# A change to a kernel

A Trainium2 kernel in raw Bass. Each change is traced through the code before it is run; then its result is given, and at the end why.

## The inputs

From the reference program:

~~~python
D_MODEL = 1024
BATCH = 1
SEQ = 256
DEPTH = 2
CONV_DIM = 512
CONV_WIDTH = 3
NSA_HEADS = 8
NSA_GROUPS = 2
HEADS_PER_GROUP = NSA_HEADS // NSA_GROUPS
HEAD_DIM = 64
ROT_DIM = HEAD_DIM // 4
ROPE_THETA = 500000.0
CMP_BLOCK = 32
CMP_STRIDE = 16
CMP_HIDDEN = 256
SLC_BLOCK = 64
N_SELECT = 16
WINDOW = 512
MEM_LEN = 256
MEM_HEADS = 4
MEM_HEAD_DIM = 128
D_FF = 2816
Q_BLOCK = 128
EPS = 1e-6
NEG = -1e30
BIG = 1e30
SPLIT_SIZES = (CONV_DIM, CONV_DIM, CONV_DIM, NSA_HEADS * HEAD_DIM, 6 * NSA_GROUPS * HEAD_DIM, 3 * NSA_HEADS, MEM_HEADS * MEM_HEAD_DIM, 3 * D_MODEL)
MIX_IN = 3 * CONV_DIM + NSA_HEADS * HEAD_DIM + 6 * NSA_GROUPS * HEAD_DIM + 3 * NSA_HEADS + MEM_HEADS * MEM_HEAD_DIM + 3 * D_MODEL
RMS_EPS = 1e-6
SSD_HEAD_DIM = 64
SSD_D_INNER = D_MODEL
SSD_HEADS = SSD_D_INNER // SSD_HEAD_DIM
SSD_GROUPS = 4
SSD_D_STATE = 128
SSD_CONV = 4
SSD_CHUNK = 256
SSD_CONV_DIM = SSD_D_INNER + 2 * SSD_GROUPS * SSD_D_STATE
DIL_HEAD_DIM = 64
DIL_HEADS_PER_GROUP = 8
def setup_inputs(seed=0):
    out = dict(first_inputs(seed))
    for name, value in second_inputs(seed + 1).items():
        if name != "x":
            out[name + "_2"] = value
    return out
def setup_inputs(seed=0):
    import zlib
    import numpy as np
    out = dict(_drawn_inputs(seed))
    spreads = {}
    factors = {'mem_norm': 6.194,
     'cmp_pos_k': 8.0,
     'cmp_k_b1': 31.362,
     'cmp_v_b1': 8.0,
     'even_conv_b_2': 8.0,
     'even_ssd_norm_w_2': 2.826,
     'even_q_norm_2': 8.0,
     'even_k_norm_2': 8.0,
     'odd_norm_w_2': 8.0,
     'odd_q_norm_2': 8.0,
     'odd_k_norm_2': 8.0}
    for name, (base, spread) in spreads.items():
        noise = np.random.default_rng([zlib.crc32(name.encode()), seed]).standard_normal(out[name].shape)
        drawn = base * np.exp(spread * noise) if base else spread * noise
        out[name] = jnp.asarray(drawn.astype(out[name].dtype))
    for name, factor in factors.items():
        out[name] = (out[name] * factor).astype(out[name].dtype)
    return out
~~~

## The kernel

This version passes the check below. Parts that the changes do not touch are left out, as marked.

~~~python
from contextlib import ExitStack
import concourse.bass as bass
import numpy as np
from concourse import mybir
F32 = mybir.dt.float32
F32R = mybir.dt.float32r
I32 = mybir.dt.int32
ALU = mybir.AluOpType
ACT = mybir.ActivationFunctionType
AX = mybir.AxisListType
P = 128
SEQ, NT = 256, 2
# ... lines 13 to 17 left out
HD = 64
# ... lines 19 to 23 left out
SSD_H, DIL_H, MOBA_H = 16, 24, 16
# ... lines 25 to 28 left out
CHUNK, SLOTS = 3072, 4
# ... lines 30 to 43 left out
AT_OUT = AT_BRANCH + BRANCH_CHUNKS
AT_FFN2 = AT_OUT + OUT_CHUNKS
LAYER_CHUNKS = AT_FFN2 + FFN_CHUNKS
EVEN_IN, EVEN_OUT = 22, 4
ODD_B, ODD_A, ODD_OUT = 8, 3, 3
AT_EA = DEPTH * LAYER_CHUNKS
AT_EO = AT_EA + EVEN_IN
AT_OB = AT_EO + EVEN_OUT
AT_OA = AT_OB + ODD_B
AT_OO = AT_OA + ODD_A
CHUNKS = AT_OO + ODD_OUT
LAST_SLOT = (LAYER_CHUNKS - 1) % SLOTS
assert LAYER_CHUNKS % SLOTS == 0 and CHUNKS % SLOTS == 0
UNIT, HIGHS = CHUNK // 3, 6
AHEAD, AHEAD_2 = 2, 3
U_FFN1, U_A, U_B, U_GATE = (3 * at for at in (AT_FFN1, AT_A, AT_B, AT_GATE))
U_BRANCH, U_FFN2 = 3 * AT_BRANCH, 3 * AT_FFN2
U_EVEN, U_OB, U_OA = (3 * at for at in (AT_EA, AT_OB, AT_OA))
U_OUT, U_EO, U_OO = (3 * at for at in (AT_OUT, AT_EO, AT_OO))
N_OUT, N_EO, N_OO = KD, 12, 8
N_BRANCH = 12
N_FFN, N_A, N_B, N_GATE, N_OB, N_OA = 3 * FT, 24, 3, 24, 24, 8
EARLY_GATES = 4
AB_UNITS = [*range(U_A, U_A + N_A), *range(U_B, U_B + N_B)]
GATE_UNITS = [*range(U_GATE, U_GATE + N_GATE)]
BRANCH_UNITS = [*range(U_BRANCH, U_BRANCH + N_BRANCH)]
OUT_UNITS = [*range(U_OUT, U_OUT + N_OUT)]
LAYER_SPLIT = [*range(U_FFN1, U_FFN1 + N_FFN), *AB_UNITS, *GATE_UNITS, *BRANCH_UNITS, *OUT_UNITS,
               *range(U_FFN2, U_FFN2 + N_FFN)]
def even_order():
    def block(c):
        return [("eb", c, j) for j in range(4)]
    def tiles(kind, some):
# ... lines 77 to 85 stand in the diff
TAIL_SPLIT = [*range(U_EVEN, U_EVEN + N_EVEN), *range(U_EO, U_EO + N_EO), *range(U_OB, U_OB + N_OB),
              *range(U_OA, U_OA + N_OA), *range(U_OO, U_OO + N_OO)]
TAIL_OB = N_EVEN + N_EO
EO_ORDER = [8, 9, 10, *range(8), 11]
EO_PARTS = {8: 0, 9: 1, 10: 2, 11: 7}
MERGED_GROUPS = [(0, 4), (4, 6), (6, 8)]
Q_TURNS, K_TURNS = ((0,), (1, 2), (3,), (4, 5)), ((6,), (7, 8), (9,), (10, 11))
assert 3 * LAYER_CHUNKS % HIGHS == 0 and U_B % HIGHS <= HIGHS - N_B
PLACES = 4
def place(u):
    for kind, first, n in (("gate", U_GATE, N_GATE), ("branch", U_BRANCH, N_BRANCH)):
        if first <= u < first + n:
            return kind, (u - first) % PLACES
    if U_OUT <= u < U_OUT + N_OUT:
        return "out", u - U_OUT
    if U_EO <= u < U_EO + N_EO:
        return ("ring", u - U_EO - 4) if 4 <= u - U_EO < 7 else ("even_out", u - U_EO)
    if U_OO <= u < U_OO + N_OO:
        return ("ring", u - U_OO - 2) if u - U_OO >= 4 else ("odd_out", u - U_OO)
    return "ring", u % HIGHS
def held_before(u):
    kind, at = place(u)
    if kind == "out":
        return GATE_UNITS[-1] if at < 3 else BRANCH_UNITS[-1]
    if kind == "even_out":
        return U_EVEN if at < 2 else U_EVEN + N_EVEN - 1
    if kind == "odd_out":
        return U_OB + N_OB - 1
    return None
def occupants(units, before):
    last = {place(u): n for n, u in zip(range(-HIGHS, 0), before)}
    free_at = []
    for n, u in enumerate(units):
# ... lines 119 to 124 left out
LAYER_ROOM = occupants(LAYER_SPLIT, LAYER_SPLIT[-HIGHS:])
TAIL_ROOM = occupants(TAIL_SPLIT, LAYER_SPLIT[-HIGHS:])
BANKS = {"G": 2, "T": 2, "Y": 4}
FIRST_BANK = {"G": 0, "T": 2, "Y": 4}
# ... lines 129 to 135 left out
EVEN_UNITS = [("dil", h, 0) for h in range(8)]
ODD_UNITS = [("moba", p, 0) for p in range(MOBA_H // 2)]
Y_STEPS = (7, 8, 10, 12)
LAG = {"mix": 2, "dil": 2, "moba": 1}
SCORE_BUFFERS = 3
BRANCHES = {"nsa": 2, "mem": 1, "dil": 3, "moba": 2}
# ... lines 142 to 147 left out
class Jobs:
# ... lines 149 to 152 left out
    def add(self, ring, *name):
        at = FIRST_BANK[ring] + self.turn[ring] % BANKS[ring]
        self.turn[ring] += 1
        self.put(at, *name)
    def put(self, bank, *name):
        self.number[name] = (bank, self.count[bank])
        self.count[bank] += 1
# ... lines 160 to 163 left out
    def four(self, name):
        for j in range(4):
            self.add("Y", name, j)
    def attention(self, tag, units):
        lag = LAG[tag]
        for s in range(len(units) + lag + 1):
# ... lines 170 to 178 left out
            if s > lag and units[s - lag - 1][2] == 0:
                self.add("Y", "PV", tag, s - lag - 1)
# ... lines 181 to 185 left out
            self.add("T", "gT", i)
        self.four(("ffn_out", f))
def layer_jobs():
    j = Jobs()
    j.ffn(0)
    for h in range(4):
        j.add("G", "mk", h)
    j.norm("mix")
    for i in range(NT):
        j.add("Y", "mv", i)
    for kind, at in MIX_TILES:
        j.add("G", kind, at)
    for kind, at in ROPED:
        j.add("T", "rot", kind, at)
    for i in range(NT):
        j.add("Y", "tok", i)
    for c in range(2):
        j.add("G", "hid", c)
    for n in range(EARLY_GATES):
        j.add("G", "gate", *divmod(n, 3))
    for name in (("hidT", 0), ("hidT", 1), ("cmp_kv",), ("cmp_S", 0), ("cmp_S", 1), ("cmp_PT",)):
        j.add("T", *name)
    j.attention("mix", MIX_UNITS)
    for m in range(KD):
        for b in range(3):
            j.add("G", "branch", m, b)
    j.four("mixed")
    j.ffn(1)
    assert all(j.turn[r] % BANKS[r] == 0 for r in BANKS), j.turn
    return j
def tail_jobs():
    j = Jobs()
# ... lines 218 to 226 stand in the diff
        j.add("T", "xs", n)
    for n in range(12):
        j.add("T", "qkT", "dil", n)
    for g in range(4):
        j.add("G", "cb", g)
# ... lines 232 to 241 stand in the diff
    for n in range(4):
        j.add("T", "yT", n)
    j.four("even_out")
    j.norm("odd")
    for c in range(6):
        for i in range(NT):
            j.add("Y", "ob", c, i)
    for n in range(8):
        j.add("T", "qkT", "moba", n)
    for s in range(MOBA_H // 2):
        for b in range(2):
            j.add("G", "S", "moba", s, b)
            j.add("T", "PT", "moba", s, b)
        j.put(4 + s % 2, "og", s)
        j.put(6 + s % 2, "PV", "moba", s)
    j.four("odd_out")
    return j
FRONT = Jobs()
FRONT.norm("mem")
LAYER, TAIL = layer_jobs(), tail_jobs()
CONST = {
    "ident": P, "inv": 1, "causal": 384, "dil0": 384, "dil1": 384, "dil2": 384, "reach": 384,
    "cmp_add": 2 * NCMP, "cmp_one": 2 * NCMP, "upto": P, "ones": P, "rotate": P,
    "cos2": 2 * ROT, "sin2": 2 * ROT,
}
PARAM = {
    "g1": KD, "gm": KD, "g2": KD, "gmem": KD, "convw": CF * 3, "posk": 32, "posv": 32,
    "b1k": 2, "b1v": 2, "w2k": 2 * HD, "w2v": 2 * HD,
}
PARAM2 = {
    "ge": KD, "go": KD, "gssd": KD, "cw": 64, "cb": 16, "dtb": SSD_H, "alog": SSD_H, "dskip": SSD_H,
    "qn_dil": HD, "kn_dil": HD, "qn_moba": HD, "kn_moba": HD,
# ... lines 274 to 281 left out
def build(nc, weights, par, par2, const, posts, x_in, mem_in, pos_in, out):
    ctx = ExitStack()
    with ctx:
        def sb(name, shape, dt=F32):
            return ctx.enter_context(nc.sbuf_tensor(name, shape, dt))
        def sem(name):
            return ctx.enter_context(nc.semaphore(name))
# ... lines 289 to 296 left out
        class Job:
            def __init__(self, *name, plus=0):
                part = FRONT if name in FRONT.number else LAYER if name in LAYER.number else TAIL
                self.at, n = part.number[name]
                self.bank = psum[:, self.at, :]
                before = 0 if part is FRONT else lay[0] * LAYER.count[self.at] + FRONT.count[self.at]
                self.round = before + n + plus
                self.full, self.free = full[self.at], free[self.at]
            def wait_empty(self, eng):
                eng.wait_ge(self.free, self.round + 1)
            def wait_full(self, eng):
                eng.wait_ge(self.full, self.round + 1)
            def wait_emptied(self, eng):
                eng.wait_ge(self.free, self.round + 2)
# ... lines 311 to 313 left out
        class Split:
            def __init__(self, u, it=0):
                tail = u >= U_EVEN
                table, room = (TAIL_SPLIT, TAIL_ROOM) if tail else (LAYER_SPLIT, LAYER_ROOM)
                if not tail and u >= 3 * LAYER_CHUNKS:
                    n = len(LAYER_SPLIT) + table.index(u - 3 * LAYER_CHUNKS)
                    free_at = n - HIGHS + 1
# ... lines 321 to 328 left out
                self.room = before + (free_at + HIGHS)
# ... lines 330 to 334 left out
        def high_part(eng, u, it=0):
            unit = Split(u, it)
            eng.wait_ge(w_full[unit.slot], unit.arrived)
            eng.wait_ge(h_room, unit.room)
            eng.activation(unit.high, unit.raw, ACT.Copy).then_inc(h_ready, 1)
        def low_part(eng, u, it=0):
            unit = Split(u, it)
            eng.wait_ge(h_ready, unit.count)
            eng.tensor_tensor(unit.low, unit.raw, unit.high.bitcast(F32), ALU.subtract).then_inc(l_ready, 1)
# ... lines 344 to 430 left out
        V = r2.take(NT, DIL_H * HD)
# ... lines 432 to 437 left out
        Z = gpost
        egT = act[:, :, :, :].rearrange("p a b t -> p (a b) t")
# ... lines 440 to 451 left out
        H_ring = region_r[:, 0:HIGHS * UNIT]
        highs = [H_ring[:, s * UNIT:(s + 1) * UNIT] for s in range(HIGHS)]
# ... lines 454 to 550 left out
        def unit_base(tag):
            return {"mix": lay[0] * len(MIX_UNITS), "dil": DEPTH * len(MIX_UNITS),
                    "moba": DEPTH * len(MIX_UNITS) + len(EVEN_UNITS)}[tag]
        def prob_tiles(kind, s, b):
# ... lines 555 to 557 left out
            elif kind == "dil":
# ... lines 559 to 562 left out
        def scores_of(kind, s):
            n = s % SCORE_BUFFERS
            if kind == "dil":
# ... lines 566 to 575 left out
        def probs_of(kind, s):
            if kind == "mem":
                return [((0, SEQ), 0), ((SEQ, 2 * SEQ), 1)]
            if kind == "dil":
# ... lines 580 to 582 left out
        block = ctx.enter_context(nc.Block())
        @block.sync
# ... lines 585 to 608 left out
        @block.gpsimd
        def _(pool):
# ... lines 611 to 614 left out
            def lows(units):
                for u in units:
                    low_part(pool, u)
            lows(range(U_FFN1, U_FFN1 + AHEAD))
            def body():
                for j, slot in enumerate((0, 1, 0)):
                    norm_low(1 + j + 3 * lay[0])
                    if j == 2:
                        low_part(pool, U_FFN2 + AHEAD_2)
# ... lines 624 to 637 left out
        @block.tensor
        def _(pe):
            lay[0] = 0
            used = []
            def mm(bank, lhsT, rhs, start, stop, signal=None):
# ... lines 643 to 645 left out
                elif used:
                    ins.then_inc(used.pop(0), 1)
            def turn(bank, tile, signal=None):
# ... lines 649 to 651 left out
                elif used:
# ... lines 653 to 884 left out
            def mixer(k):
# ... lines 886 to 926 left out
                ws = [H_ring[:, U_B % HIGHS * UNIT:(U_B % HIGHS + N_B) * UNIT], ring_r[:, AT_B % SLOTS, :]]
# ... lines 928 to 1080 left out
            def heads_turned(tag, some, tiles):
                for n in some:
                    qk, f = divmod(2 * n, tiles)
                    job = Job("qkT", tag, n)
                    job.wait_empty(pe)
                    base = 4 if tag == "moba" else 0
                    pe.wait_ge(qk_ready, base + 2 * qk + 2)
                    for t in range(2):
                        for i in range(NT):
                            turn(job.bank[:, t * SEQ + i * P:t * SEQ + (i + 1) * P],
                                 QK[:, qk, i, (f + t) * P:(f + t + 1) * P], job.full if t and i else None)
# ... lines 1092 to 1101 left out
            def even_unit(*name):
                return U_EVEN + EVEN_AT[name]
            def even_tile(kind, t):
                u = even_unit(kind, t)
                split_feature(Job(kind, t), u)
                if u % 3 == 2 or u == last_even:
                    used.append(w_used[u // 3 % SLOTS])
            def even_block(c, weave=lambda j: None):
                token_block("eb", c, even_unit("eb", c, 0), last_even, weave)
            def first_rows(i, some):
                for kk in some:
                    u = even_unit("eb", 0, kk // 2)
                    unit, job = Split(u), Job("eb", 0, i)
# ... lines 1115 to 1130 left out
            for t in range(0, 5):
                even_tile("xbc", t)
            even_block(1)
            for t in range(5, 10):
                even_tile("xbc", t)
            even_block(2)
            for t in range(10, 16):
                even_tile("xbc", t)
            unit = Split(even_unit("dt"))
            pe.wait_ge(l_ready, unit.count)
            for i in range(NT):
                job = Job("dt", i)
                job.wait_empty(pe)
                for kk in range(KD):
                    products(job.bank[:, 0:SSD_H], [h[:, i, kk, :] for h in (hH, hL)],
                             [w[:, kk * SSD_H:(kk + 1) * SSD_H] for w in (unit.high, unit.low)],
                             kk == 0, kk == KD - 1, job.full if kk == KD - 1 else None)
            unit_used(even_unit("dt"), last_even)
            even_block(3)
            pe.wait_ge(conv_act, 16)
            for n in range(4):
                i, half = n // 2, n % 2
                job = Job("xs", n)
                job.wait_empty(pe)
                for kk in range(4):
                    turn(job.bank[:, kk * P:(kk + 1) * P], xbcT[:, 4 * half + kk, i * P:(i + 1) * P],
                         job.full if kk == 3 else None)
            def state_products(some):
                for g in some:
                    job = Job("cb", g)
                    job.wait_empty(pe)
                    b_, c_ = xbcT[:, 8 + g, :], xbcT[:, 12 + g, :]
                    mm(job.bank[:, 0:SEQ], b_[:, 0:P], c_, True, True)
                    mm(job.bank[:, SEQ:3 * P], b_[:, P:SEQ], c_[:, P:SEQ], True, True, job.full)
            even_block(4)
            state_products((0, 1))
            even_block(5)
# ... lines 1168 to 1175 stand in the diff
            a = dts[:, 7, :].rearrange("p (i h) -> p i h", i=NT)
            mm(job.bank[:, 0:SSD_H], C("upto"), a[:, 0, :], True, True)
            mm(job.bank[:, SSD_H:2 * SSD_H], C("ones"), a[:, 0, :], True, False)
            mm(job.bank[:, SSD_H:2 * SSD_H], C("upto"), a[:, 1, :], False, True, job.full)
            job.wait_emptied(pe)
            acs = dts[:, 2, :].rearrange("p (i h) -> p i h", i=NT)
            job = Job("acsT")
            job.wait_empty(pe)
# ... lines 1184 to 1205 stand in the diff
                    job.wait_empty(pe)
                    for hh in range(2):
                        h = 2 * n + hh
# ... lines 1209 to 1217 stand in the diff
                        h = 2 * (n - 1) + hh
                        e, cols = ebuf[:, (n - 1) % 2, hh, :], slice(h % 8 * HD, (h % 8 + 1) * HD)
                        j0, j1 = outs[h // 8], outs[2 + h // 8]
                        if h % 8 == 0:
                            j0.wait_empty(pe)
                            j1.wait_empty(pe)
                        last = h % 8 == 7
                        mm(j0.bank[:, cols], e[:, 0:P], xdt[:, 0, h * HD:(h + 1) * HD], True, True,
                           j0.full if last else None)
                        mm(j1.bank[:, cols], e[:, P:2 * P], xdt[:, 0, h * HD:(h + 1) * HD], True, False)
                        mm(j1.bank[:, cols], e[:, 2 * P:3 * P], xdt[:, 1, h * HD:(h + 1) * HD], False, True,
                           j1.full if last else None)
            all_emptied(pe, [("qkT", "dil", n) for n in range(12)])
            def head_tile(qk, tile, half):
                return QK[half * HD:(half + 1) * HD, qk, :, tile * P:(tile + 1) * P]
# ... lines 1233 to 1239 stand in the diff
                    job = Job("yT", 2 * i + half)
                    job.wait_empty(pe)
                    for kk in range(4):
                        f = 4 * half + kk
                        turn(job.bank[:, kk * P:(kk + 1) * P], ysb[:, i, f * P:(f + 1) * P],
                             job.full if kk == 3 else None)
            def even_rows(i, some):
                def split_done(n):
                    kk = EO_ORDER[n]
                    pe.wait_ge(eL_ready, EO_PARTS.get(kk, 3 + kk // 4) + 1)
                project_rows("even_out", U_EO, 12, lambda n: (evenH[:, EO_ORDER[n], :], evenL[:, EO_ORDER[n], :]),
                             split_done, i, some)
            states_turned(0)
            even_rows(0, range(3))
            states_turned(1)
            even_rows(0, range(3, 12))
            pe.wait_ge(eL_ready, len(EO_PARTS) + 4)
            even_rows(1, range(12))
            norm("odd", 8)
            normed("odd")
            parted(7)
            def odd_block(c):
                token_block("ob", c, U_OB + 4 * c, None)
            for c in range(5):
                odd_block(c)
            heads_turned("moba", range(4), 8)
            odd_block(5)
            heads_turned("moba", range(4, 8), 8)
            all_emptied(pe, [("qkT", "moba", n) for n in range(8)])
            last = len(ODD_UNITS) - 1
            def odd_rows(i, some):
                project_rows("odd_out", U_OO, 8, lambda kk: (oddH[:, kk, :], oddL[:, kk, :]),
# ... lines 1272 to 1277 left out
            def first_rows(s):
                if s == last + 1:
                    odd_rows(0, range(0, 4))
                elif s == last + 2:
                    odd_rows(0, range(4, 6))
            attention("moba", ODD_UNITS,
                      lambda s, b: odd_qkT[b * HD:(b + 1) * HD, s, :],
                      lambda s, b: odd_qkT[b * HD:(b + 1) * HD, 8 + s, :],
                      lambda s, b: [V[:, n, (2 * s + b) * HD:(2 * s + b + 1) * HD] for n in range(NT)],
# ... lines 1287 to 1290 left out
        @block.scalar
        def _(act_):
# ... lines 1293 to 1296 left out
            def norm(k, source=x, after=None, tiles=range(NT)):
                for i in tiles:
# ... lines 1299 to 1301 left out
                    elif source is x:
# ... lines 1303 to 1320 left out
            def split(first, lo, hi):
                for u in range(first + lo, first + hi):
                    high_part(act_, u)
# ... lines 1324 to 1329 left out
            def ffn(f, k):
# ... lines 1331 to 1333 left out
                split(first, AHEAD_2 + 1 if f else AHEAD, HIGHS)
# ... lines 1335 to 1339 left out
                def body(it):
                    for c in range(SLOTS):
                        silu(c, it)
                        for n in range(3):
                            high_part(act_, first + HIGHS + 3 * c + n, it)
# ... lines 1345 to 1355 left out
            def copy(job, dst, src, func=ACT.Copy, **kw):
                job.wait_full(act_)
                act_.activation(dst, src, func, **kw).then_inc(job.free, 1)
            def attention(tag, units, extra=None):
# ... lines 1360 to 1371 left out
                def evacuate(s, branches):
                    kind = units[s][0]
                    for b in branches:
# ... lines 1375 to 1382 left out
                        copy(job, PTs[:, s % 2, b * 384:b * 384 + n], job.bank[:, 0:n])
# ... lines 1384 to 1393 left out
            def mixer(k):
                def memory_keys(h):
                    job = Job("mk", h)
                    copy(job, mkT[:, h, :], job.bank[:, 0:SEQ])
# ... lines 1398 to 1403 left out
                for u in AB_UNITS[:HIGHS]:
                    high_part(act_, u)
# ... lines 1406 to 1409 left out
                for i in range(NT):
                    job = Job("mv", i)
                    copy(job, mv[:, i, :], job.bank)
                for n, (kind, at) in enumerate(MIX_TILES):
                    if 1 <= n < len(AB_UNITS) - HIGHS + 1:
                        high_part(act_, AB_UNITS[n + HIGHS - 1])
                    job = Job(kind, at)
                    if kind == "u":
                        copy(job, usb[:, at % 2, :], job.bank[:, 0:SEQ])
                    elif (kind, at) in ROPED:
                        copy(job, rope_in[:, ROPED.index((kind, at)), :], job.bank[:, 0:SEQ])
                    elif kind == "qm":
                        copy(job, qmT[:, at, :], job.bank[:, 0:SEQ])
                for i in range(NT):
# ... lines 1424 to 1426 left out
                    copy(job, gate[:, i, :], job.bank[:, 2 * P:2 * P + 24], ACT.Sigmoid)
                Job("cg", CF - 1).wait_emptied(act_)
                for c in range(2):
                    job = Job("hid", c)
                    copy(job, usb[0:2 * NCMP, c, :], job.bank[0:2 * NCMP, 0:256])
                    if c == 0:
                        for u in GATE_UNITS[:3]:
                            high_part(act_, u)
# ... lines 1435 to 1459 left out
                copy(job, vc, job.bank[:, HD:3 * HD].rearrange("p (g d) -> p g d", g=2))
                def gate_copy(n):
                    job = Job("gate", *divmod(n, 3))
                    copy(job, sg[:, n, :], job.bank[:, 0:SEQ], ACT.Sigmoid)
# ... lines 1464 to 1467 left out
                for n in (3, 4):
                    high_part(act_, GATE_UNITS[n])
                act_.wait_ge(cmp_sub, lay[0] + 1)
                act_.activation(cs, cs, ACT.Exp, scale=SCALE).then_inc(cmp_exp, 1)
                for n in (2, 3):
                    high_part(act_, GATE_UNITS[n + 3])
                    gate_copy(n)
                def gates(s):
                    for n in gates_at(s):
                        if n + 3 < N_GATE:
                            high_part(act_, GATE_UNITS[n + 3])
                        gate_copy(n)
                    if s == 1:
                        job = Job("cmp_PT")
                        copy(job, PcT, job.bank.rearrange("p (g t) -> p g t", g=2))
                    if s in Y_STEPS:
                        branch_high(Y_STEPS.index(s))
                    if s >= len(MIX_UNITS):
                        high_part(act_, BRANCH_UNITS[s - len(MIX_UNITS)])
                def branch_high(g):
# ... lines 1488 to 1491 left out
                    elif g == 1:
# ... lines 1493 to 1497 left out
                for n in range(2):
                    branch_high(4 + n)
                    high_part(act_, BRANCH_UNITS[2 + n])
                table(ACT.Sqrt)
                for u in BRANCH_UNITS[PLACES:] + OUT_UNITS[:3]:
                    high_part(act_, u)
# ... lines 1504 to 1510 left out
                for u in OUT_UNITS[3:5]:
                    high_part(act_, u)
                merged_high(2)
                for u in OUT_UNITS[5:]:
                    high_part(act_, u)
# ... lines 1516 to 1526 left out
            act_.activation(small[:, 14:15], eps, ACT.Copy).then_inc(h_room, HIGHS - 1)
# ... lines 1528 to 1538 left out
            def highs_to(n):
                for u in TAIL_SPLIT[highs_done[0]:min(n, N_EVEN)]:
                    high_part(act_, u)
                highs_done[0] = max(highs_done[0], n)
# ... lines 1543 to 1550 left out
            def tiles_convolved(some):
                for t in some:
                    highs_to(EVEN_AT["xbc", t] + HIGHS)
                    job = Job("xbc", t)
                    copy(job, xp[:, t % 2, 3:3 + SEQ], job.bank[:, 0:SEQ])
                    if t >= 1:
                        convolved(t - 1)
            def block_copied(c, turned=((), (), (), ()), root_at=None):
                for j in range(4):
                    if j == root_at:
                        qk_root(1, 0, DIL_H)
                    highs_to(EVEN_AT["eb", c, j] + HIGHS)
                    for n in turned[j]:
                        qk, f = divmod(2 * n, 12)
                        job = Job("qkT", "dil", n)
                        copy(job, QK[:, qk, :, f * P:(f + 2) * P].rearrange("p i (t c) -> p t i c", t=2),
                             job.bank.rearrange("p (t i c) -> p t i c", t=2, i=NT), scale=A2(("qs_dil", "ks_dil")[qk]))
                for i in range(NT):
                    job = Job("eb", c, i)
                    if c < 6:
                        copy(job, QK[:, c // 3, i, c % 3 * 512:(c % 3 + 1) * 512], job.bank)
                    elif c < 9:
                        copy(job, V[:, i, (c - 6) * 512:(c - 5) * 512], job.bank)
                    else:
                        copy(job, Z[:, i, (c - 9) * 512:(c - 8) * 512], job.bank)
            norm_parts("even", [0])
            highs_to(HIGHS - 1)
            norm_parts("even", [1])
            highs_to(HIGHS)
            act_.wait_ge(conv_done, 1)
            act_.wait_ge(gains_ready, 1)
            block_copied(0)
            tiles_convolved(range(0, 5))
            block_copied(1)
            tiles_convolved(range(5, 10))
            block_copied(2)
            tiles_convolved(range(10, 16))
            convolved(15)
            dt3 = dts[:, :, :].rearrange("p k (i h) -> p k i h", i=NT)
            for i in range(NT):
                job = Job("dt", i)
                copy(job, dt3[:, 0, i, :], job.bank[:, 0:SSD_H])
            block_copied(3, root_at=2)
            for n in range(4):
                i, half = n // 2, n % 2
                job = Job("xs", n)
                copy(job, xtok[:, i, half * 512:(half + 1) * 512], job.bank)
            block_copied(4)
            own(act_.activation(neg_a, A2("alog"), ACT.Exp))
            act_.wait_ge(dt_abs, 1)
            act_.activation(dts[:, 2, :], dts[:, 2, :], ACT.Exp, scale=-1.0).then_inc(dt_exp, 1)
            block_copied(5)
            block_copied(6)
            qk_root(1, 1, DIL_H)
            block_copied(7, Q_TURNS)
            block_copied(8)
            block_copied(9, K_TURNS)
            job = Job("acs")
            copy(job, dts[:, 2, :], job.bank[:, 0:2 * SSD_H])
# ... lines 1610 to 1628 stand in the diff
            def mixed_high(kk):
                for head in (2 * (kk - 8), 2 * (kk - 8) + 1):
# ... lines 1631 to 1636 stand in the diff
                    act_.wait_ge(y_sq, 1)
                    act_.activation(stat[:, 1, 0:8], stat[:, 0, 0:8], ACT.Sqrt, bias=eps, scale=1.0 / 256)\
                        .then_inc(y_std, 1)
                    high_part(act_, U_EO + 7)
                if s == 9:
                    high_part(act_, U_EO + 8)
                    mixed_high(8)
                    mixed_high(9)
            attention("dil", EVEN_UNITS, even_highs_made)
            mixed_high(10)
            for n in range(4):
                i, half = n // 2, n % 2
                Job("yT", n).wait_emptied(act_)
                some = slice(4 * half, 4 * half + 4)
                act_.activation(evenH[:, some, i * P:(i + 1) * P], even_mixedT[:, some, i * P:(i + 1) * P], ACT.Copy)\
                    .then_inc(eH_ready, 1)
                if n < 3:
                    high_part(act_, U_EO + 9 + n)
            mixed_high(11)
            table(ACT.Sqrt)
            norm(8, after="even_out", tiles=[0])
            split(U_OB, 0, AHEAD)
            norm(8, after="even_out", tiles=[1])
            norm_parts("odd")
            for c in range(6):
                split(U_OB, AHEAD if c == 0 else 4 * c + 4, min(4 * c + 8, N_OB + 4))
                for i in range(NT):
                    job = Job("ob", c, i)
                    dst = QK[:, c // 2, i] if c < 4 else V[:, i, :]
                    copy(job, dst[:, c % 2 * 512:(c % 2 + 1) * 512], job.bank)
                if c in (2, 4):
                    qk_root(2, c // 4, MOBA_H)
                if c >= 4:
                    for n in range(4 * (c - 4), 4 * (c - 4) + 4):
                        job = Job("qkT", "moba", n)
                        copy(job, odd_qkT[:, 2 * n:2 * n + 2, :], job.bank.rearrange("p (t s) -> p t s", t=2),
# ... lines 1673 to 1677 left out
            def out_gates(s):
                if s + 4 < N_OA:
                    high_part(act_, U_OA + s + 4)
                for n in odd_out_at.get(s, ()):
                    high_part(act_, U_OO + n)
                if s >= 4:
                    mixed_high(s - 4)
                if s < N_OA:
                    job = Job("og", s)
                    copy(job, ogT[:, s, :], job.bank[:, 0:SEQ])
# ... lines 1688 to 1695 left out
        @block.vector
        def _(dve):
# ... lines 1698 to 1732 left out
            def split(first, lo, hi):
                for u in range(first + lo, first + hi):
                    low_part(dve, u)
# ... lines 1736 to 1752 left out
            def ffn(f, k, gain):
# ... lines 1754 to 1758 left out
                split(first, ahead, HIGHS)
# ... lines 1760 to 1786 left out
                def lows(c, it):
                    for n in range(3):
                        low_part(dve, first + HIGHS + 3 * c + n, it)
# ... lines 1790 to 1806 left out
            def attention(tag, units, evacuate, extra=None):
                base = unit_base(tag)
                def front(s):
# ... lines 1810 to 1814 left out
                    for b in range(BRANCHES[kind]):
# ... lines 1816 to 1822 left out
                        mask = C(f"dil{b}") if kind == "dil" else C("causal")
                        if kind == "dil":
# ... lines 1825 to 1836 left out
                    if kind == "dil":
# ... lines 1838 to 1875 left out
            def mixer(k, p):
# ... lines 1877 to 1881 left out
                for u in AB_UNITS[:HIGHS]:
                    low_part(dve, u)
# ... lines 1884 to 1899 left out
                for n, (kind, at) in enumerate(MIX_TILES):
                    if 1 <= n < len(AB_UNITS) - HIGHS + 1:
                        low_part(dve, AB_UNITS[n + HIGHS - 1])
# ... lines 1903 to 1915 left out
                    elif kind == "bg":
# ... lines 1917 to 1920 left out
                    elif kind in ("kc", "vc"):
# ... lines 1922 to 2000 left out
                for m in range(KD):
                    for b in range(3):
                        if (m, b) == (6, 1):
                            dve.wait_ge(l_ready, Split(U_OUT).count - 1)
                        if (m, b) in out_lows:
                            low_part(dve, OUT_UNITS[out_lows[m, b]])
# ... lines 2007 to 2022 left out
                for u in OUT_UNITS[3:5]:
                    low_part(dve, u)
                dve.wait_ge(merged, KD * lay[0] + KD)
                merged_low(2)
                for u in OUT_UNITS[5:]:
                    low_part(dve, u)
# ... lines 2029 to 2080 left out
            def lows_to(n):
                for u in TAIL_SPLIT[lows_done[0]:min(n, N_EVEN)]:
                    low_part(dve, u)
                lows_done[0] = max(lows_done[0], n)
# ... lines 2085 to 2089 left out
            lows_to(HIGHS - 1)
# ... lines 2091 to 2097 left out
            for t in range(16):
                lows_to(EVEN_AT["xbc", t] + 4)
# ... lines 2100 to 2164 left out
            def even_copied(qk, i):
                for c in range(3):
                    Job("eb", 3 * qk + c, i).wait_emptied(dve)
# ... lines 2168 to 2196 left out
                dve.tensor_tensor(dt3[:, 7], dt3[:, 6], bc(neg_a, 1, NT), ALU.mult).then_inc(a_ready, 1)
            def states_masked(some):
                for g in some:
                    job = Job("cb", g)
                    job.wait_full(dve)
                    dve.tensor_tensor(cbm[:, g, :], job.bank[:, 0:384], C("reach"), ALU.mult).then_inc(job.free, 1)
            def stepped():
                dt3 = dts[:, :, :].rearrange("p k (i h) -> p k i h", i=NT)
                all_emptied(dve, [("xs", n) for n in range(4)])
                own.settle()
                for i in range(NT):
                    ins = dve.tensor_tensor(xdt[:, i, :].rearrange("p (h d) -> p h d", h=SSD_H),
                                            xtok[:, i, :].rearrange("p (h d) -> p h d", h=SSD_H),
                                            bc(dt3[:, 6, i], 2, HD), ALU.mult)
                    if i:
                        ins.then_inc(xdt_ready, 1)
            def skipped():
                for i in range(NT):
                    own(dve.tensor_tensor(yt[:, i, :].rearrange("p (h d) -> p h d", h=SSD_H),
                                          xtok[:, i, :].rearrange("p (h d) -> p h d", h=SSD_H),
                                          bc(A2("dskip"), 2, HD), ALU.mult))
            EVEN_STEPS = {("squares", 0, 0): 34, ("squares", 0, 1): 36, ("normed", 0, 0): 38, ("normed", 0, 1): 40,
                          ("squares", 1, 0): 48, ("squares", 1, 1): 50, ("normed", 1, 0): 52, ("normed", 1, 1): 55}
            def even_between(*step):
                if step == ("squares", 1, 0):
                    states_masked((2, 3))
                lows_to(EVEN_STEPS[step])
                if step == ("normed", 0, 1):
                    time_steps()
                    states_masked((0, 1))
                    lows_to(42)
                    stepped()
                    lows_to(46)
# ... lines 2230 to 2236 stand in the diff
                cols = slice(half * 512, (half + 1) * 512)
                Job("scan", 2 + half).wait_full(dve)
                for i in range(NT):
                    job = Job("scan", 2 * i + half)
                    job.wait_full(dve)
                    dve.tensor_tensor(ysb[:, i, cols], job.bank, yt[:, i, cols], ALU.add).then_inc(job.free, 1)
            for n in range(9):
                if n >= 1:
# ... lines 2245 to 2250 stand in the diff
                    for hh in range(2):
                        h = 2 * n + hh
                        for i in range(NT):
                            e = ebuf[:, n % 2, hh, 0:SEQ] if i == 0 else ebuf[:, n % 2, hh, SEQ:384]
                            ins = dve.tensor_scalar(e, job.bank[:, hh * SEQ + i * P:(hh + 1) * SEQ],
                                                    acs[:, i * SSD_H + h:i * SSD_H + h + 1], 0.0,
                                                    ALU.subtract, ALU.min)
                            if hh and i:
                                ins.then_inc(job.free, 1)
                            else:
# ... lines 2261 to 2269 stand in the diff
            def even_out(unit, job, rows):
                _, h, _ = unit
                dve.tensor_tensor(even_mixedT[rows, 8 + h // 2, :], job.bank[rows, 0:SEQ], egT[rows, h // 2, :],
                                  ALU.mult).then_inc(job.free, 1)
            y8 = ysb.rearrange("p i (g d) -> p (i g) d", g=4)
            def mixed_low(kk):
                dve.wait_ge(eH_ready, EO_PARTS[kk] + 1)
                dve.tensor_tensor(evenL[:, kk, :], even_mixedT[:, kk, :], evenH[:, kk, :].bitcast(F32), ALU.subtract)\
                    .then_inc(eL_ready, 1)
            def y_steps(s):
                if s == 0:
                    scanned(1)
                elif s in (1, 2):
                    if s == 1:
                        all_emptied(dve, [("scan", j) for j in range(4)])
                    dve.wait_ge(z_ready, 1)
                    own(dve.tensor_tensor(ysb[:, s - 1], ysb[:, s - 1], Z[:, s - 1, :], ALU.mult))
                elif s in (3, 4):
                    own.settle()
                    own(dve.tensor_tensor(yt[:, s - 3], ysb[:, s - 3], ysb[:, s - 3], ALU.mult))
                elif s == 5:
                    own.settle()
                    dve.tensor_reduce(stat[:, 0, 0:8], yt.rearrange("p i (g d) -> p (i g) d", g=4), AX.X, ALU.add)\
                        .then_inc(y_sq, 1)
                elif s == 9:
                    dve.wait_ge(y_std, 1)
                    own(dve.reciprocal(stat[:, 2, 0:8], stat[:, 1, 0:8]))
                elif s == 10:
                    own.settle()
                    dve.tensor_tensor(y8, y8, bc(stat[:, 2, 0:8], 2, 256), ALU.mult).then_inc(y_ready, 1)
                if 6 <= s <= 9:
                    low_part(dve, U_EO + s - 4)
                elif s == 10:
                    mixed_low(8)
                    low_part(dve, U_EO + 6)
                elif s == 11:
                    mixed_low(9)
            attention("dil", EVEN_UNITS, even_out, y_steps)
# ... lines 2308 to 2325 left out
            low_part(dve, U_EO + 7)
            turned_states(2)
            low_part(dve, U_EO + 8)
            turned_states(3)
            states_low(2)
            low_part(dve, U_EO + 9)
            states_low(3)
            low_part(dve, U_EO + 10)
            for head in (6, 7):
                Job("PV", "dil", head).wait_emptied(dve)
            mixed_low(11)
            low_part(dve, U_EO + 11)
# ... lines 2338 to 2354 left out
            def odd_lows(lo, hi):
                for u in TAIL_SPLIT[TAIL_OB + lo:TAIL_OB + hi]:
                    low_part(dve, u)
# ... lines 2358 to 2370 left out
            def gate_lows(s):
                if s + 4 < N_OA:
                    odd_lows(28 + s, 29 + s)
                if 5 <= s <= 8:
                    for n in (2 * s - 10, 2 * s - 9):
                        low_part(dve, U_OO + n)
# ... lines 2377 to 2453 left out
    tiles = [mtile(w, o * CONV + f * P) for f in range(CF) for o in (0, 2, 1)]
# ... lines 2455 to 2474 left out
def tail_chunks(v):
# ... lines 2476 to 2481 left out
    pieces = {("eb", c, j): np.concatenate([w[k * P:(k + 1) * P, a:a + 512] for k in (2 * j, 2 * j + 1)], 1)
              for c, a in enumerate(starts) for j in range(4)}
    pieces.update({("xbc", t): mtile(w, xbc0 + t * P) for t in range(16)})
    pieces.update({("eg", t): mtile(w, g0 + t * P) for t in range(4)})
# ... lines 2486 to 2528 left out
    def tiles(a):
        return np.ascontiguousarray(a[0].reshape(NT, P, D).transpose(1, 0, 2))
# ... lines 2531 to 2550 left out
~~~

## The check

Each version is built for the chip and then run in the instruction-level simulator with its race detector on. The run must end, and the outputs must be finite and agree with the reference within bounds. A version can fail by a data race, a semaphore race, a deadlock, NaN or inf, wrong values, a read of memory that it has not written, or a refusal by the build. The simulator fills memory that was never written with NaN and refuses most reads of bytes that still belong to an earlier tile.

## Change 1, to the kernel above

~~~diff
--- before.py
+++ after.py
@@ -77,9 +77,9 @@
         return [(kind, t) for t in some]
     order = block(0) + tiles("xbc", range(0, 5)) + block(1) + tiles("xbc", range(5, 10)) + block(2)
     order += tiles("xbc", range(10, 16)) + [("dt",)]
-    for c in range(3, 11):
+    for c in (3, 4, 5, 6, 7, 9, 10):
         order += block(c)
-    return order + tiles("eg", range(4))
+    return order + tiles("eg", range(4)) + block(8)
 EVEN_ORDER = even_order()
 EVEN_AT = {name: n for n, name in enumerate(EVEN_ORDER)}
 N_EVEN = len(EVEN_ORDER)
@@ -218,9 +218,10 @@
     j.norm("even")
     for t in range(16):
         j.add("G", "xbc", t)
-    for c in range(10):
+    for c in range(11):
         for i in range(NT):
-            j.add("Y", "eb", c, i)
+            if c != 8:
+                j.add("Y", "eb", c, i)
     for i in range(NT):
         j.add("T", "dt", i)
     for n in range(4):
@@ -232,10 +233,10 @@
     for name in ("acs", "acsT"):
         j.add("T", name)
     j.four("scan")
-    for i in range(NT):
-        j.put(2 + i, "eb", 10, i)
     for t in range(4):
         j.put(2 + t % 2, "eg", t)
+    for i in range(NT):
+        j.put(2 + i, "eb", 8, i)
     for n in range(8):
         j.add("G", "decay", n)
     j.attention("dil", EVEN_UNITS)
@@ -1168,8 +1169,8 @@
             state_products((2, 3))
             even_block(6)
             even_block(7, lambda j: heads_turned("dil", Q_TURNS[j], 12))
-            even_block(8)
-            even_block(9, lambda j: heads_turned("dil", K_TURNS[j], 12))
+            even_block(9)
+            even_block(10, lambda j: heads_turned("dil", K_TURNS[j], 12))
             pe.wait_ge(a_ready, 1)
             job = Job("acs")
             job.wait_empty(pe)
@@ -1184,22 +1185,23 @@
             for i in range(NT):
                 turn(job.bank[0:SSD_H, i * P:(i + 1) * P], acs[:, i, :], job.full if i else None)
             def last_rows(n):
-                u = even_unit("eb", 10, n)
+                u = even_unit("eb", 8, n)
                 unit = Split(u)
                 pe.wait_ge(l_ready, unit.count)
                 for kk in (2 * n, 2 * n + 1):
                     for i in range(NT):
-                        job = Job("eb", 10, i)
+                        job = Job("eb", 8, i)
                         if kk == 0:
                             job.wait_empty(pe)
                         products(job.bank, [h[:, i, kk, :] for h in (hH, hL)],
                                  [w[:, kk % 2 * 512:(kk % 2 + 1) * 512] for w in (unit.high, unit.low)],
                                  kk == 0, kk == KD - 1, job.full if kk == KD - 1 else None)
                 unit_used(u, last_even)
-            last_rows(0)
+            even_tile("eg", 0)
             job.wait_emptied(pe)
             pe.wait_ge(xdt_ready, 1)
             outs = [Job("scan", j) for j in range(4)]
+            ROWS_AT = {4: 0, 5: 1, 7: 2}
             for n in range(9):
                 if n < 8:
                     job = Job("decay", n)
@@ -1209,9 +1211,9 @@
                         mm(job.bank[:, hh * SEQ:(hh + 1) * SEQ], ident[0:SSD_H, h:h + 1].broadcast_to([SSD_H, P]),
                            acsT[0:SSD_H, :], True, True, job.full if hh else None)
                 if n < 3:
-                    last_rows(n + 1)
-                elif 4 <= n < 8:
-                    even_tile("eg", n - 4)
+                    even_tile("eg", n + 1)
+                elif n in ROWS_AT:
+                    last_rows(ROWS_AT[n])
                 if n >= 1:
                     pe.wait_ge(decay_done, n)
                     for hh in range(2):
@@ -1233,7 +1235,8 @@
             attention("dil", EVEN_UNITS,
                       lambda s, b: head_tile(0, 4 * b + s // 2, s % 2),
                       lambda s, b: head_tile(1, 4 * b + s // 2, s % 2),
-                      lambda s, b: [V[:, n, (8 * b + s) * HD:(8 * b + s + 1) * HD] for n in range(NT)])
+                      lambda s, b: [V[:, n, (8 * b + s) * HD:(8 * b + s + 1) * HD] for n in range(NT)],
+                      lambda s: last_rows(3) if s == 0 else None)
             pe.wait_ge(y_ready, 1)
             def states_turned(i):
                 for half in range(2):
@@ -1610,19 +1613,16 @@
             job = Job("acsT")
             copy(job, acsT[0:SSD_H, :], job.bank[0:SSD_H, 0:SEQ])
             for n in range(8):
-                highs_to(EVEN_AT["eb", 10, 0] + n + HIGHS)
-                if n == 3:
-                    for i in range(NT):
-                        job = Job("eb", 10, i)
-                        copy(job, Z[:, i, 512:1024], job.bank)
+                highs_to(EVEN_AT["eg", 0] + n + HIGHS)
+                if n < 4:
+                    job = Job("eg", n)
+                    copy(job, egT[:, n, :], job.bank[:, 0:SEQ])
+                elif n == 6:
+                    for u in (U_EO, U_EO + 1):
+                        high_part(act_, u)
                 act_.wait_ge(decay_in, n + 1)
                 e = ebuf[:, n % 2]
                 act_.activation(e, e, ACT.Exp).then_inc(decay_exp, 1)
-                if n >= 6:
-                    high_part(act_, U_EO + n - 6)
-                if n >= 4:
-                    job = Job("eg", n - 4)
-                    copy(job, egT[:, n - 4, :], job.bank[:, 0:SEQ])
             all_emptied(act_, [("eb", c, i) for c in (9, 10) for i in range(NT)] + [("eg", t) for t in range(4)])
             own(act_.activation(Z[:, :, :], Z[:, :, :], ACT.Silu))
             act_.activation(egT, egT, ACT.Silu).then_inc(z_ready, 1)
@@ -1631,6 +1631,10 @@
                     Job("PV", "dil", head).wait_emptied(act_)
                 act_.activation(evenH[:, kk, :], even_mixedT[:, kk, :], ACT.Copy).then_inc(eH_ready, 1)
             def even_highs_made(s):
+                if s == 0:
+                    for i in range(NT):
+                        job = Job("eb", 8, i)
+                        copy(job, V[:, i, 2 * 512:3 * 512], job.bank)
                 if 1 <= s <= 5:
                     high_part(act_, U_EO + s + 1)
                 if s == 8:
@@ -2230,7 +2234,7 @@
             lows_to(33)
             heads_normed(1, DIL_H, even_copied, (A2("qn_dil"), A2("kn_dil")), even_between)
             skipped()
-            lows_to(EVEN_AT["eb", 10, 0] + 2)
+            lows_to(EVEN_AT["eg", 0] + 2)
             Job("acs").wait_emptied(dve)
             acs = dts[:, 2, :]
             def scanned(half):
@@ -2245,6 +2249,8 @@
                     dve.wait_ge(decay_exp, n)
                     e = ebuf[:, (n - 1) % 2]
                     dve.tensor_tensor(e, e, bc(cbm[:, (n - 1) // 2, :], 1, 2), ALU.mult).then_inc(decay_done, 1)
+                if n >= 7:
+                    low_part(dve, U_EO + n - 7)
                 if n < 8:
                     job = Job("decay", n)
                     job.wait_full(dve)
@@ -2261,9 +2267,7 @@
                                 own(ins)
                     job.wait_emptied(dve)
                     dve.memset(small[:, 52:53], 0.0).then_inc(decay_in, 1)
-                    lows_to(EVEN_AT["eb", 10, 0] + n + 3)
-                    if n >= 6:
-                        low_part(dve, U_EO + n - 6)
+                    lows_to(EVEN_AT["eg", 0] + n + 3)
                 if n == 6:
                     own.settle()
                     scanned(0)
~~~

### Trace

1. Hunks in order.
 - `even_order`: emits blocks 3-7, 9, 10, then `eg` 0-3, then block 8. Unit indices and H ring positions move.
 - `tail_jobs`, Y ring: (`eb`, 8, i) leaves banks 4-7 and (`eb`, 10, i) enters.
 - `tail_jobs`, puts: `eg` on banks 2, 3, 2, 3, then (`eb`, 8, i) on banks 2 and 3.
 - PE: `even_block(9)` and `even_block(10, ...K_TURNS...)` replace 8 and 9.
 - PE: `last_rows` works on block 8; `eg` 0 comes first, `eg` 1-3 at n = 0-2, rows 0-2 at n = 4, 5, 7.
 - PE attention: extra callback `last_rows(3)` at s = 0.
 - Scalar: the decay loop copies `eg` at n < 4 and splits U_EO and U_EO+1 at n = 6; the copy of block 10 into `Z` goes.
 - Scalar `even_highs_made`: at s = 0 copies block 8 into `V[:, i, 1024:1536]`.
 - Vector: the `lows_to` base becomes `eg` 0, and the U_EO lows move to n = 7, 8.

2. Unit indices after hunk 1.
 - Block 0 is 0-3, xbc 0-4 is 4-8, block 1 is 9-12, xbc 5-9 is 13-17, block 2 is 18-21, xbc 10-15 is 22-27 and dt is 28.
 - Block 3 is 29-32, block 4 is 33-36, block 5 is 37-40, block 6 is 41-44 and block 7 is 45-48.
 - Block 9 is 49-52, block 10 is 53-56, `eg` is 57-60 and block 8 is 61-64.
 - N_EVEN = 65, as before: 11*4 + 16 + 1 + 4. Anything computed from N_EVEN keeps its value.

3. Banks. `eb` jobs on Y are still 20 (ten blocks of two), so the ring phase for "scan" holds. Blocks 9 and 10 take the ring positions of old 8 and 9: block 9 reuses block 6's banks and block 10 reuses block 7's. On banks 2 and 3 the puts number six before and after, with `eg` now ahead of block 8. PE issues `eg` 0, 1, 2, 3 and then rows of block 8, which matches that order. The numbering closes.

4. Does each engine walk the blocks in the same new order? PE runs 7, 9, 10. On ScalarE the lines just before the hunk at 1610 are `block_copied(7, Q_TURNS)`, `block_copied(8)`, `block_copied(9, K_TURNS)`, then `job = Job("acs")`. No hunk touches them. The headers confirm it: the hunk at 1233 turns 7 lines into 8 and brings the offset to 3, and the next is `-1610,19 +1613,16`, again offset 3. ScalarE therefore still asks for block 8 after block 7, and never calls `block_copied(10)`.

5. ScalarE by hand. `block_copied(7, Q_TURNS)` at j = 3 runs `highs_to(48 + 6)`, so highs 0-53 are made; it then copies qkT 4, 5 and block 7. `qk_root(1, 1, DIL_H)` is already behind. Next is `block_copied(8)` at j = 0: `highs_to(EVEN_AT["eb", 8, 0] + HIGHS)` = `highs_to(67)`, and `TAIL_SPLIT[highs_done[0]:min(n, N_EVEN)]` is indices 54-64. Eleven high parts come before any copy.

6. Can ScalarE get through them? Each does `eng.wait_ge(h_room, unit.room)` before its write. The H ring has `HIGHS` = 6 places and `place(u)` gives `u % HIGHS`, so high n takes the place of n - 6. High 61 needs unit 55 (block 10, j = 2) consumed; high 64 needs unit 58, which is `eg` 1. The body of `occupants` is partly left out, but `free_at = n - HIGHS + 1` in `Split` shows the same rule for the neighbouring case.

7. How far does PE get meanwhile? Block 9 (49-52): its Y banks were freed by the copies of block 6, its highs up to 53 exist, and VectorE's `EVEN_STEPS` reach lows 48-55 without needing a ScalarE copy of blocks 9 or 10. Block 9 can finish. Block 10 needs the banks of block 7, already copied. Its weave is `heads_turned("dil", K_TURNS[j], 12)` with K_TURNS = (6,), (7, 8), (9,), (10, 11). T has 2 banks and the qkT jobs are consecutive, so job 6 reuses job 4's bank, 7 reuses 5's, and 8 reuses 6's.

8. Who empties qkT 6? Only ScalarE, through `for n in turned[j]` inside `block_copied(9, K_TURNS)`, which follows `block_copied(8)`. PE stops at `job.wait_empty(pe)` for qkT 8, within the weave of j = 1. The body of `token_block` is left out, so whether the weave comes before or after unit j is not visible. Either way PE has consumed at most index 54, and high 61 needs 55.

9. Is there an escape if that weave is misjudged? With all turns free, PE would reach `Job("acs")` and then `job.wait_emptied(pe)`. The emptying copy is ScalarE's `copy(job, dts[:, 2, :], ...)`, issued after `block_copied(9, K_TURNS)`. `even_tile("eg", 0)` and `eg` 1 come after that wait on PE, yet high 64 needs `eg` 1 consumed. The same circle closes a second time. ScalarE's queue is strict FIFO by the Trainium skill's PSUM page, so no later copy overtakes a waiting ACTIVATE.

10. Even with room for every high, `block_copied(8)` would then call `copy(Job("eb", 8, 0))`, whose `wait_full` needs PE's `last_rows(3)`. That sits in the dilated attention, behind the same `acs` wait. A third, independent circle, which does not rest on the ring arithmetic.

11. Could VectorE break it? It makes lows only after `eng.wait_ge(h_ready, unit.count)` and increments neither qkT's nor acs's `free`. It ends up waiting at `Job("acs").wait_emptied(dve)`. No help comes from there.

12. Remaining places, briefly. Lows: the last `lows_to(57 + 7 + 3)` is 65 after the cap, and lows U_EO, U_EO+1 follow at n = 7 and 8, after index 64, so `l_ready` order holds. Highs: the n = 3 call already reaches 57 + 3 + 6 = 66, capped at 65, so U_EO at n = 6 is in sequence. `V` for heads 16-23 is read only by the third dilated branch's PV; the copy at s = 0 would precede its first use only if the callback position fits, which omitted attention lines decide. `all_emptied` on blocks 9 and 10 would cover `Z`, had block 10 been copied anywhere; no printed line now does.

13. An earlier fault? Up to block 7 all engines agree with the old order and banks, and the block 9 products go to freed banks. Nothing printed races or reads unwritten bytes before the stop.

14. Forecast: the unchanged ScalarE calls `block_copied(8)` and `block_copied(9, K_TURNS)` disagree with PE's order 9, 10. ScalarE waits for room or for block 8, PE waits for ScalarE's copies of qkT 6 and acs, and this happens on every schedule. The missing block 10 copy and double block 8 copy rank behind it, being unreachable. A deadlock is expected.

Verdict before the run: it deadlocks (chance of passing: 3 in 100).

### Result

The version deadlocked.

~~~text
DeadlockException: Deadlock detected!
simulate(): machine quiescent with 6 timeline(s) still parked — deadlock:
  Core 0: PE waits for ACT, ACT waits for PE.
  The program has branches, so an instruction said to be still to come may never run.
  Core 0: PE is stuck at I-7750 (EventSemaphore, just before kernel.py:650): free2 (Sem110) is 57 and must be >= 58. ACT I-11324 (Activation, kernel.py:1361) would add 1, but comes 7 instructions after I-11313, where ACT is stuck; 35 more instructions would add to it.
  Core 0: ACT is stuck at I-11313 (Activation, kernel.py:340): h_room (Sem126) is 467 and must be >= 468. PE I-7770 (Matmult, kernel.py:650) would add 1, but comes 18 instructions after I-7750, where PE is stuck; 60 more instructions would add to it.
  Core 0: DVE is stuck at I-14230 (EventSemaphore, just before kernel.py:2261): free2 (Sem110) is 57 and must be >= 61. ACT I-11324 (Activation, kernel.py:1361) would add 1, but comes 7 instructions after I-11313, where ACT is stuck; 35 more instructions would add to it.
  Core 0: PL is stuck at I-328 (EventSemaphore, just before kernel.py:344): l_ready (Sem125) is 465 and must be >= 483. DVE I-14238 (TensorTensor, kernel.py:344) would add 1, but comes 6 instructions after I-14230, where DVE is stuck; 57 more instructions would add to it.
  Core 0: SP is stuck at I-14996 (FusedRegOps, just before kernel.py:601): w_used2 (Sem122) is 42 and must be >= 43. PE I-7790 (Matmult, kernel.py:650) would add 1, but comes 36 instructions after I-7750, where PE is stuck; 5 more instructions would add to it.
~~~

## Trying a fix

Steps 4 to 8 found it. PE's `free2` wait for 58 is qkT 8 waiting for qkT 6 to be emptied; ACT's `h_room` wait for 468 fits high 61. DVE's 61 is the `acs` wait. ScalarE must walk blocks 9 and 10.

~~~diff
--- before.py
+++ after.py
@@ -1607,6 +1607,6 @@
             qk_root(1, 1, DIL_H)
             block_copied(7, Q_TURNS)
-            block_copied(8)
-            block_copied(9, K_TURNS)
+            block_copied(9)
+            block_copied(10, K_TURNS)
             job = Job("acs")
             copy(job, dts[:, 2, :], job.bank[:, 0:2 * SSD_H])
~~~

ScalarE now asks for highs up to 62 across blocks 9 and 10, as before the change, empties the qkT jobs in PE's order, and fills both halves of `Z`. The decay loop's highs, lows and banks 2 and 3 close on paper. The remaining risk is block 8 finishing inside attention: the left-out callback position, and whether attention buffers share bytes with `hH` and `hL`, which PE now reads until s = 0. Chance of passing: 77 in 100.

The patched version passed the check.

The run confirms that two ScalarE calls in PE's order cure the fault with no added order; the patched version was not run on a chip. It gives up no part of the change, and no other printed place needs mending. The callback position and the bytes near `hH` and `hL` lay in left-out lines, and the pass bears on them in the simulator alone. "highs up to 62" is a count: `highs_to(62)` ends at index 61.

## Why change 1 failed

Engines that share a bank have to take its jobs in one order, and engines that share a ring of split weights have to take its units in one order. A look-ahead may only ask for units whose places are freed without waiting on anything later in the asking engine's own queue, and a copy may only wait for products of which the same holds. Before the change both engines took blocks 8 and 9 in turn, and each `highs_to` call in them asked for highs up to five past the unit that its step named.

The rule comes from the code's waits, plus the Trainium skill's strict FIFO for ScalarE in its PSUM page. The same semaphore cycle would hang a chip (not run).

The trace in hindsight. Steps 4 to 8 decided it, and VectorE's stop at the acs wait agrees with step 11. One number in step 7 is one too high: `EVEN_STEPS` ends at `lows_to(55)`, which makes lows only up to index 54; block 9 ends at 52, so nothing rests on it. Step 8 only bounded PE's progress, because `token_block` is left out. The printed lines do not fix the exact high where ScalarE stopped, so the try's high 61 is a likely reading. Step 6 relied partly on the left-out body of `occupants`, and the `h_room` wait is in keeping with it. The missing block 10 copy into `Z` and the double copy of block 8 were real but unreached, and the patched version has neither. The doubt in step 12 over the callback position of the late `V` copy is settled for the simulator by the patched version's pass.

To carry over. When a change reorders work that several engines walk in step, list each engine's calls in the new order, unchanged lines included, and check that every look-ahead such as `highs_to` needs only places whose present users are consumed without waiting on a later copy of the same queue.
